# A change to a kernel

A Trainium2 kernel in Tile for eight cores. Each change is traced through the code before it is run; then its result is given, and at the end why.

## The inputs

From the reference program:

~~~python
D_MODEL = 1024
BATCH = 1
SEQ = 2048
DEPTH = 2
DEC_BATCH = 1
DEC_SEQ = 256
PAST_LEN = 128
N_MIXERS = 2
N_ATTN_LAYERS = (DEPTH + 1) // 2
N_FNET_LAYERS = DEPTH // 2
DA_HEADS = 8
DA_HEAD_DIM = D_MODEL // DA_HEADS // 2
DA_V_DIM = 2 * DA_HEAD_DIM
FN_GROUPS = 8
FN_GROUP_DIM = D_MODEL // FN_GROUPS
Q_BLOCK = 128
EPS = 1e-6
SUBLN_EPS = 1e-5
LAMBDA_STD = 0.1
kernel_name = "diffattn_fnet_interleaved_encoder"
_drawn_inputs = setup_float32
def setup_float32(seed: int = 0) -> dict:
    key = jax.random.key(0)
    ks = jax.random.split(key, 16)
    D = D_MODEL
    na, nf = N_ATTN_LAYERS, N_FNET_LAYERS
    nrm = jax.random.normal
    return {
        "x_prompt": nrm(ks[0], (BATCH, SEQ, D), jnp.float32),
        "x_sample": nrm(ks[1], (DEC_BATCH, DEC_SEQ, D), jnp.float32),
        "attn_norm": 1.0 + 0.01 * nrm(ks[2], (na, D), jnp.float32),
        "attn_w_in": nrm(ks[3], (na, D, 4 * D), jnp.float32) * D ** -0.5,
        "attn_lambda_q1": LAMBDA_STD * nrm(ks[4], (na, DA_HEAD_DIM), jnp.float32),
        "attn_lambda_k1": LAMBDA_STD * nrm(ks[5], (na, DA_HEAD_DIM), jnp.float32),
        "attn_lambda_q2": LAMBDA_STD * nrm(ks[6], (na, DA_HEAD_DIM), jnp.float32),
        "attn_lambda_k2": LAMBDA_STD * nrm(ks[7], (na, DA_HEAD_DIM), jnp.float32),
        "attn_subln": 1.0 + 0.01 * nrm(ks[8], (na, DA_V_DIM), jnp.float32),
        "attn_w_out": nrm(ks[9], (na, D, D), jnp.float32) * D ** -0.5,
        "fnet_norm": 1.0 + 0.01 * nrm(ks[10], (nf, D), jnp.float32),
        "fnet_w_in": nrm(ks[11], (nf, D, 2 * D), jnp.float32) * D ** -0.5,
        "fnet_w_out": nrm(ks[12], (nf, D, D), jnp.float32) * D ** -0.5,
        "final_norm": 1.0 + 0.01 * nrm(ks[13], (D,), jnp.float32),
    }
def setup_float32(seed=0):
    import zlib
    import numpy as np
    out = dict(_drawn_inputs(seed))
    spreads = {}
    factors = {'attn_norm': 5.878,
     'attn_lambda_k1': 3.78,
     'attn_lambda_q2': 3.988,
     'attn_subln': 8.0,
     'fnet_norm': 8.0,
     'final_norm': 5.483}
    for name, (base, spread) in spreads.items():
        noise = np.random.default_rng([zlib.crc32(name.encode()), seed]).standard_normal(out[name].shape)
        drawn = base * np.exp(spread * noise) if base else spread * noise
        out[name] = __import__('jax').numpy.asarray(drawn.astype(out[name].dtype))
    for name, factor in factors.items():
        out[name] = (out[name] * factor).astype(out[name].dtype)
    return out
def setup_inputs():
    return {k: jnp.asarray(v).astype(jnp.bfloat16) for k, v in setup_float32(0).items()}
~~~

## The kernel

This version passes the check below. Parts that the changes do not touch are left out, as marked.

~~~python
import numpy as np
import concourse.bass as bass
from concourse import mybir
from concourse.libnrt import PhysicalAddress
from concourse.replica_groups import logical_to_physical_core_id, get_dma_mask_from_physical
F32, F16, BF = mybir.dt.float32, mybir.dt.float16, mybir.dt.bfloat16
ALU = mybir.AluOpType
AF = mybir.ActivationFunctionType
GROUPS = [list(range(8))]
S = 2048
SS = 256
T = S + SS
D = 1024
KT = 8
OWN = 288
def input_shard_spec():
    return {}
def _tables():
# ... lines 19 to 31 left out
    sc = 8.0 / np.sqrt(256.0 * 128.0)
    ds = np.stack([np.cos(a2), -np.sin(a2)], 1) * sc
# ... lines 34 to 45 left out
def _body(tc, ins, outs):
# ... lines 47 to 50 left out
    PSUM = bass.MemoryType.PSUM
# ... lines 52 to 56 left out
        tc.add_manual_dep(dma.ins, inst.ins.name, mybir.DependencyInfo(mybir.DependencyClass.Sync, mybir.DependencyReason.DATA), reason=reason)
    def opened(outs_, sems):
        x = tc.collective(replica_groups=GROUPS, shared_outs=outs_, sems=sems)
        return x, x.__enter__()
    def a2a(cc, k, dst, src):
        inc = cc.remote_dma_broadcast_einops(dst[:], src[:], remote_sem=cc.sems[k], rearrange="R P S F -> S P R F")
        cc.wait_inc(cc.sems[k], inc, acquire=[dst[:]])
    with ExitStack() as es, nc.allow_non_contiguous_dma(reason="small loads"):
        per = es.enter_context(tc.sbuf_pool(name="per", bufs=1))
        att = es.enter_context(tc.sbuf_pool(name="att", bufs=1))
        ones_bf = per.tile([128, 128], BF, name="ones_bf")
# ... lines 68 to 74 left out
        idh = per.tile([128, 128], F16, name="idh")
        idb = per.tile([128, 128], BF, name="idb")
        qT = att.tile([128, T], F16, name="qT")
        kT = att.tile([128, T], F16, name="kT")
        V = att.tile([128, 18, 129], F16, name="V")
        zg = att.tile([128, 18, 128], F16, name="zg")
        bias = att.tile([128, 3968], F16, name="bias")
        xown = per.tile([128, KT, OWN], BF, name="xown")
        slope = per.tile([128, 1], F32, name="slope")
        neglam = per.tile([128, 1], F32, name="neglam")
        gsub = per.tile([128, 1], F32, name="gsub")
        gf = per.tile([128, KT], F32, name="gf")
        gab = per.tile([128, KT], BF, name="gab")
        gfb = per.tile([128, KT], BF, name="gfb")
        gsb = per.tile([128, 1], BF, name="gsb")
        lamv = per.tile([128, 4, 64], BF, name="lamv")
        rc = per.tile([128, 18], F32, name="rc")
        rch = per.tile([128, 18], F32, name="rch")
        rsS = per.tile([128, SS], F32, name="rsS")
        send1 = per.tile([128, 8, OWN], F16, name="send1")
        xw = es.enter_context(tc.sbuf_pool(name="xw", bufs=1))
        xT = xw.tile([128, KT, T], BF, name="xT")
        wg = xw.tile([128, KT, 4, 128], F16, name="wg")
        late = es.enter_context(tc.sbuf_pool(name="late", bufs=1, reuse_waits="tile"))
        wo = late.tile([128, KT, D], BF, name="wo")
        wo_src = ins["attn_w_out"][0].rearrange("(t p) c -> p t c", p=128)
        wi_src = ins["fnet_w_in"][0].rearrange("(t p) c -> p t c", p=128)
        with tc.tile_pool(name="aps", bufs=1, space=PSUM) as ap, tc.sbuf_pool(name="atw", bufs=1, reuse_waits="tile") as aw:
            big = lambda: ap.tile([128, 1024], F32, name="sp", bufs=3)
# ... lines 104 to 110 stand in the diff
            nc.gpsimd.dma_start(out=slope[:], in_=tb["slopes"][bass.ds(pid_g, 1), :, :].rearrange("a p o -> (a p) o"))
            nc.gpsimd.dma_start(out=gab[:], in_=ins["attn_norm"][0].rearrange("(t p) -> p t", p=128))
            for j in (1, 0):
                wbs[j] = load_w(nc.scalar, pid_a, j)
            for o, n in ((0, 256), (256, 256), (512, 512), (1024, 512), (1536, 512)):
                nc.sync.dma_start(out=xT[:, :, o:o + n], in_=xp[0, o:o + n, :], transpose=True)
            pid_s = nc.sync.partition_id()
            wbs[2] = load_w(nc.sync, pid_s, 2)
            nc.sync.dma_start(out=xT[:, :, 2048:2304], in_=xs[0], transpose=True)
            wbs[3] = load_w(nc.sync, pid_s, 3)
            for i, nm in enumerate(("attn_lambda_q1", "attn_lambda_k1", "attn_lambda_q2", "attn_lambda_k2")):
                nc.sync.dma_start(out=lamv[:, i, :], in_=ins[nm][0:1, :].to_broadcast([128, 64]))
# ... lines 123 to 125 left out
            bm = aw.tile([128, 2, 128], F16, name="bm", tag="y", bufs=2)
# ... lines 127 to 131 left out
            nc.gpsimd.memset(V[:, :, 128:129], 1.0)
            warm = aw.tile([128, 512], BF, name="warm", tag="sqj", bufs=2)
            nc.vector.memset(warm[:], 0.0)
            wp = bank()
# ... lines 136 to 139 left out
            qp0 = kq0[:, 512:1024]
            s4s = {}
            sss = {}
            def proj(out, j, o, n, ts=range(KT)):
                for t in ts:
                    nc.tensor.matmul(out, wg[:, t, j, :], xT[:, t, o:o + n], start=t == 0, stop=t == KT - 1)
# ... lines 146 to 152 stand in the diff
                s4 = aw.tile([128, 4, 512], BF, name="s4", tag="pt", bufs=7)
                nc.vector.tensor_add(s4[:, :, :n], sq[:, 0:4, :n], sq[:, 4:8, :n])
                s4s[ci] = s4
            def stat(ci):
                ss = bank()
                for t in range(4):
                    nc.tensor.matmul(ss[:], ones_bf[:], s4s[ci][:, t, :], start=t == 0, stop=t == 3)
                sss[ci] = ss
            def rstd(cis):
                for ci in cis:
                    nc.scalar.activation(rs[:, 512 * ci:512 * ci + 512], sss[ci][:], AF.Ln, scale=1.0 / D, bias=epsx[:, 0:1])
                for ci in cis:
                    nc.scalar.activation(rs[:, 512 * ci:512 * ci + 512], rs[:, 512 * ci:512 * ci + 512], AF.Exp, scale=-0.5)
            def k_out(ci, ps, n=512, r=None):
                o = 512 * ci
                nc.vector.tensor_mul(kT[:, o:o + n], ps, rs[:, o:o + n] if r is None else r)
            def q_out(ci, ps, n=512, r=None):
                o = 512 * ci
                nc.vector.scalar_tensor_tensor(qT[:, o:o + n], ps, -1.0, rs[:, o:o + n] if r is None else r, op0=ALU.mult, op1=ALU.mult)
            def ln(ci):
                nc.scalar.activation(rs[:, 512 * ci:512 * ci + 512], sss[ci][:], AF.Ln, scale=1.0 / D, bias=epsx[:, 0:1])
            def ex(ci):
                nc.scalar.activation(rs[:, 512 * ci:512 * ci + 512], rs[:, 512 * ci:512 * ci + 512], AF.Exp, scale=-0.5)
# ... lines 176 to 180 left out
            squares(0, 0, 512)
            nc.vector.tensor_scalar(bias[:], bias[:], scalar1=slope[:, 0:1], scalar2=None, op0=ALU.mult)
            stat(0)
            squares(1, 512, 512)
# ... lines 185 to 187 left out
            squares(2, 1024, 512)
# ... lines 189 to 193 left out
            k_out(0, kp[0])
            q_out(0, qp0)
            k_out(1, kp[1])
            proj(kp[3], 1, 1536, 512)
            squares(3, 1536, 512)
            ln(2)
            def scores(t, c):
                sps = [big(), big()]
                for h in (0, 512):
                    for m in range(2):
                        k0 = c * 1024 + h
                        nc.tensor.matmul(sps[m][:, h:h + 512], qT[64 * m:64 * m + 64, t * 128:t * 128 + 128],
                                         kT[64 * m:64 * m + 64, k0:k0 + 512], start=True, stop=True)
                return sps
            sps00 = scores(0, 0)
            stat(3)
            ln(3)
# ... lines 211 to 219 stand in the diff
                    MX[t] = aw.tile([128, 2, 2], F32, name="mx", bufs=4)
                mx = MX[t]
                bo = 1920 - 128 * t + c * 1024
                nc.vector.tensor_tensor_reduce(
                    out=SB[t][m][:, c * 1024:c * 1024 + 1024], in0=sp[:], in1=bias[:, bo:bo + 1024], scale=0.125,
                    scalar=3e38 if c == 0 else mx[:, m, 0:1], op0=ALU.add, op1=ALU.min, accum_out=mx[:, m, c:c + 1])
            def softmax(t, m, split=1):
                p = aw.tile([128, 2048], F16, name="p", bufs=3)
                pt = aw.tile([128, 16, 128], F16, name="pt", bufs=7)
                n = 2048 // split
                for i in range(split):
                    nc.scalar.activation(p[:, n * i:n * i + n], SB[t][m][:, n * i:n * i + n], AF.Exp, scale=-1.0, bias=MX[t][:, m, 1:2])
                    nc.sync.dma_start_transpose(out=pt[:, 16 // split * i:16 // split * (i + 1), :], in_=p[:, n * i:n * i + n])
                PT[t, m] = pt
            events = {}
# ... lines 235 to 272 stand in the diff
                def u0():
                    dg = aw.tile([128, 2, 128], F32, name="dg", tag="sqj", bufs=2)
                    nc.gpsimd.tensor_mul(dg[:], idb[:].unsqueeze(1).to_broadcast([128, 2, 128]), rc[:, 16:18].unsqueeze(2).to_broadcast([128, 2, 128]))
                    hold["dg"] = dg
                def u1():
                    rp = bank((128, 256))
                    nc.tensor.matmul(rp[:], ones_f[:], hold["dg"][:].rearrange("p a b -> p (a b)"), start=True, stop=True)
                    nc.scalar.copy(rsS[:], rp[:])
# ... lines 281 to 293 stand in the diff
                    def f():
                        if m == 0 and k0 == 0:
                            OS[t] = bank((128, 2, 129))
                        for kb in range(k0, k0 + 8):
                            nc.tensor.matmul(OS[t][:, m, :], PT[t, m][:, kb, :], V[:, kb, :], start=kb == 0, stop=kb == 15)
                        if m == 1 and k0 == 8:
                            pv_done(t)
                    return f
# ... lines 302 to 315 stand in the diff
                zb = zg[:, g[0]:g[0] + n]
                def c1():
                    r = aw.tile([128, 4, 2], F32, name="r", bufs=2)
                    nc.vector.reciprocal(r[:, :n], O[:, :n, :, 128])
# ... lines 320 to 327 stand in the diff
                        nc.gpsimd.tensor_add(dd[:, :n], pr[:, :n, 0], pr[:, :n, 1])
                        nc.gpsimd.tensor_mul(pr[:, :n, 0], dd[:, :n], dd[:, :n])
                        hold["pr"] = pr
                    hold["dd"] = dd
                def c2():
                    dd = hold["dd"]
                    st = aw.tile([128, 4], F32, name="st", bufs=2)
                    rr = aw.tile([128, 4], F32, name="rr", bufs=2)
                    y = aw.tile([128, 4, 128], F16, name="y", bufs=2)
# ... lines 337 to 350 stand in the diff
                def c3():
# ... lines 352 to 362 stand in the diff
                else:
                    later(1, c1)
                    later(4, c2)
                    later(8, c3)
            def sample_scores():
                SB[16] = aw.tile([128, 2, 2, 256], F32, name="sbS", tag="sb", bufs=4)
                MX[16] = aw.tile([128, 2, 2], F32, name="mx", bufs=4)
                for t in (16, 17):
                    sp = big()
                    for m in range(2):
                        nc.tensor.matmul(sp[:, 512 * m:512 * m + 256], qT[64 * m:64 * m + 64, t * 128:t * 128 + 128],
                                         kT[64 * m:64 * m + 64, 2048:2304], start=True, stop=True)
                    for m in range(2):
                        bo = 1920 - 128 * (t - 16)
                        nc.vector.tensor_tensor_reduce(
                            out=SB[16][:, t - 16, m], in0=sp[:, 512 * m:512 * m + 256], in1=bias[:, bo:bo + 256], scale=0.125,
                            scalar=3e38, op0=ALU.add, op1=ALU.min, accum_out=MX[16][:, t - 16, m:m + 1])
            def sample_softmax():
                p = aw.tile([128, 2, 2, 256], F16, name="pS", tag="p", bufs=3)
                pt = aw.tile([128, 8, 128], F16, name="ptS", tag="pt", bufs=7)
                for t in range(2):
                    for m in range(2):
                        nc.scalar.activation(p[:, t, m], SB[16][:, t, m], AF.Exp, scale=-1.0, bias=MX[16][:, t, m:m + 1])
                nc.sync.dma_start_transpose(out=pt[:], in_=p[:].rearrange("p a b c -> p (a b c)"))
                PT[16] = pt
            def sample_pv_units():
                def mk(t):
                    def f():
                        OS[t] = bank((128, 2, 129))
                        for m in range(2):
                            for kb in range(2):
                                nc.tensor.matmul(OS[t][:, m, :], PT[16][:, 4 * (t - 16) + 2 * m + kb, :], V[:, 16 + kb, :], start=kb == 0, stop=kb == 1)
                        pv_done(t)
                    return f
# ... lines 397 to 403 stand in the diff
                    q.pop(0)()
            def lambdas():
                lj = aw.tile([128, 64], F32, name="lj", tag="sqj", bufs=2)
                ls = aw.tile([128, 2], F32, name="ls")
                for i in range(2):
                    nc.vector.tensor_tensor_reduce(out=lj[:], in0=lamv[:, 2 * i, :], in1=lamv[:, 2 * i + 1, :], scale=1.0, scalar=0.0,
                                                   op0=ALU.mult, op1=ALU.add, accum_out=ls[:, i:i + 1])
                nc.scalar.activation(ls[:], ls[:], AF.Exp)
                nc.vector.tensor_tensor(neglam[:], ls[:, 1:2], ls[:, 0:1], op=ALU.subtract)
                nc.vector.tensor_scalar(neglam[:], neglam[:], scalar1=-0.2, scalar2=None, op0=ALU.add)
            def prelude():
                sc = bank((128, 18))
                for b in range(16):
                    for t in range(4):
                        nc.tensor.matmul(sc[:, b:b + 1], s4s[b // 4][:, t, 128 * (b % 4):128 * (b % 4) + 128], ones_bf[:, 0:1], start=t == 0, stop=t == 3)
                columns(sc, 0, 16)
            def columns(sc, b0, nb):
                nc.vector.tensor_scalar(rc[:, b0:b0 + nb], sc[:, :nb], scalar1=1.0 / D, scalar2=1e-6, op0=ALU.mult, op1=ALU.add)
                nc.gpsimd.tensor_tensor(rc[:, b0:b0 + nb], rc[:, b0:b0 + nb], nhalf[:, 0:nb], op=ALU.pow)
                nc.gpsimd.tensor_scalar(rch[:, b0:b0 + nb], rc[:, b0:b0 + nb], scalar1=0.5, scalar2=None, op0=ALU.mult)
            def prelude_sample():
                sc = bank((128, 2))
                for b in range(2):
                    for t in range(4):
                        nc.tensor.matmul(sc[:, b:b + 1], s4s[4][:, t, 128 * b:128 * b + 128], ones_bf[:, 0:1], start=t == 0, stop=t == 3)
                columns(sc, 16, 2)
            fold_w(nc.vector, 2)
            wsteps = [(wo, wo_src, i, slice(0, D)) for i in range(KT)]
            for t in range(16):
                for s in range(2):
                    h = half[0]
                    sps = sps00 if h == 0 else scores(t, s)
                    for f in events.pop(h, ()):
                        f()
                    for m in range(2):
                        ttr(t, s, m, sps[m])
                    if h == 0:
                        prelude()
# ... lines 442 to 456 stand in the diff
                        lambdas()
                    if h == 19:
                        sample_scores()
                    if h == 16:
                        nc.gpsimd.tensor_copy(xown[:, :, 0:128], xT[:, :, bass.ds(pid_g * 128, 128)])
                        nc.gpsimd.tensor_copy(xown[:, :, 128:256], xT[:, :, bass.ds(pid_g * 128 + 1024, 128)])
                        nc.gpsimd.tensor_copy(xown[:, :, 256:288], xT[:, :, bass.ds(pid_g * 32 + 2048, 32)])
# ... lines 464 to 474 stand in the diff
                    else:
                        run(others, 2 if t < 3 or t in (5, 8) else 1)
# ... lines 477 to 484 stand in the diff
                        f()
                    run(pv_units(t)[2 * m:2 * m + 2], 2)
                    half[0] += 1
            recv1 = att.tile([128, 8, OWN], F16, name="recv1", tag="V")
            x1, c1 = opened([recv1[:]], 1)
            while events:
                for f in events.pop(half[0], ()):
                    f()
                half[0] += 1
            a2a(c1, 0, recv1, send1)
            x1.__exit__(None, None, None)
        _post(tc, ins, outs, es, locals())
def _post(tc, ins, outs, es, env):
    nc = tc.nc
    ENG = mybir.EngineType
    PSUM = bass.MemoryType.PSUM
    names = ("tb", "att", "xw", "late", "wo", "wi", "wi_src", "recv1", "xown", "gf", "ones_bf", "epsx", "nhalf", "idb", "after", "opened", "a2a")
    (tb, att, xw, late, wo, wi, wi_src, recv1, xown, gf, ones_bf, epsx, nhalf, idb, after, opened, a2a) = [env[k] for k in names]
    post = es.enter_context(tc.sbuf_pool(name="post", bufs=1, reuse_waits="tile"))
    dft = post.tile([128, 8, 4, 512], F16, name="dft")
    wf = post.tile([128, KT, D], BF, name="wf")
    csn = post.tile([128, 2, 256], F16, name="csn")
    ny = post.tile([128, 1], F16, name="ny")
    dsm = post.tile([128, 2, 2, 256], F16, name="dsm")
    m32 = post.tile([128, 128], F32, name="m32")
    x2 = post.tile([128, KT, OWN], F32, name="x2")
    x2p = post.tile([128, KT, OWN], BF, name="x2p")
    xg = xw.tile([128, KT, OWN], BF, name="xg", tag="wg")
    send2 = att.tile([128, 8, OWN], F16, name="send2", tag="qT")
    recv2 = att.tile([128, 8, OWN], F16, name="recv2", tag="kT")
# ... lines 515 to 521 stand in the diff
    x2c, c2 = opened([recv2[:]], 1)
    ss = b2()
    for c in range(KT):
        ps = b1()
        for h in range(KT):
            mm = nc.tensor.matmul(ps[:, :OWN], wo[:, h, c * 128:(c + 1) * 128], recv1[:, h, :], start=h == 0, stop=h == KT - 1)
        if c == 0:
# ... lines 529 to 532 left out
            for t in range(0, KT, 4):
                nc.sync.dma_start(out=wi[:, t:t + 4, D:2 * D], in_=wi_src[:, t:t + 4, D:2 * D])
# ... lines 535 to 537 left out
        nc.scalar.activation(xg[:, c, :], x2[:, c, :], AF.Copy, scale=gf[:, c:c + 1])
        sq = post.tile([128, OWN], BF, name="sq2", bufs=3)
        nc.scalar.activation(sq[:], x2[:, c, :], AF.Square)
        if c >= 1:
            nc.tensor.matmul(ss[:, :OWN], ones_bf[:], sqp[:], start=c == 1, stop=False)
        sqp = sq
        o, i = parity(x2p[:, c], x2[:, c])
        for two in range(2):
            nc.gpsimd.tensor_copy(o[:, two], i[:, two])
        nc.gpsimd.tensor_copy(x2p[:, c, 256:288], x2[:, c, 256:288])
# ... lines 548 to 550 left out
    def proj(c):
        ps = b1()
        for t in range(KT):
            mm = nc.tensor.matmul(ps[:, :OWN], wi[:, t, c * 128:(c + 1) * 128], xg[:, t, :], start=t == 0, stop=t == KT - 1)
        return ps, mm
    ups = []
    for g in range(8):
        ups.append(proj(g)[0])
        if g == 0:
            nc.tensor.matmul(ss[:, :OWN], ones_bf[:], sqp[:], start=False, stop=True)
            nc.scalar.activation(lnp[:], ss[:, :OWN], AF.Ln, scale=1.0 / D, bias=epsx[:, 0:1])
            nc.scalar.activation(r2[:], lnp[:], AF.Exp, scale=-0.5)
# ... lines 563 to 565 left out
    def zproj(g):
        ps, mm = proj(8 + g)
        zn = post.tile([128, OWN], F16, name="zn", bufs=3)
        nc.vector.tensor_mul(zn[:], ps[:, :OWN], r2[:])
        th = post.tile([128, OWN], F16, name="th", bufs=3)
        nc.scalar.activation(th[:], zn[:], AF.Tanh, scale=0.5)
        o, i = parity(sz[:, g], th)
        _, j = parity(sz[:, g], zn)
        nc.vector.scalar_tensor_tensor(o, i, 1.0, j, op0=ALU.add, op1=ALU.mult)
        nc.vector.scalar_tensor_tensor(sz[:, g, 256:288], th[:, 256:288], 1.0, zn[:, 256:288], op0=ALU.add, op1=ALU.mult)
    for g in range(3):
        zproj(g)
    s3e = post.tile([128, 8, 160], BF, name="s3e")
    s3o = post.tile([128, 8, 128], BF, name="s3o")
    r3e = post.tile([128, 8, 160], BF, name="r3e")
    r3o = post.tile([128, 8, 128], BF, name="r3o")
    XA = post.tile([128, 2, 8, 256], F16, name="XA")
    XS = post.tile([128, 2, 256], F16, name="XS")
    us = post.tile([128, 256], F16, name="us")
    q = post.tile([128, 2, 512], F32, name="q")
    x3c, c3 = opened([r3e[:], r3o[:]], 2)
    nc.gpsimd.tensor_copy(us[:].rearrange("p (r i) -> p r i", r=8), recv2[:, :, 256:288])
    def group_dft(f):
        for R in range(0, 8, 2):
            xa = b1((128, 2, 256))
            for i in range(2):
                mm = nc.tensor.matmul(xa[:, i, :], recv2[:, R + i, 0:128], csn[:, 0, :], start=True, stop=False, skip_group_check=True)
                nc.tensor.matmul(xa[:, i, :], recv2[:, R + i, 128:256], csn[:, f, :], start=False, stop=True, skip_group_check=True)
            if R % 4:
                nc.scalar.copy(XA[:, f, R:R + 2], xa[:])
# ... lines 596 to 598 left out
    def seq_dft(par, misc):
# ... lines 600 to 603 left out
        nc.scalar.copy(q[:, par, :], Q[:])
# ... lines 605 to 617 left out
    for h in range(2):
        dd = nc.sync.dma_start(out=wf[:, 4 * h:4 * h + 4, :], in_=ins["fnet_w_out"][0].rearrange("(t p) c -> p t c", p=128)[:, 4 * h:4 * h + 4, :])
        after(dd, mm, "after the second exchange")
    xa = b1((128, 2, 256))
    for f in range(2):
        nc.tensor.matmul(xa[:, f, :], us[:, 128 * f:128 * f + 128], csn[:, 0, :], start=True, stop=True, skip_group_check=True)
    nc.scalar.copy(XS[:], xa[:])
    zproj(3)
    misc = b1()
    n = 0
    for t in range(2):
        for j in range(2):
            nc.tensor.matmul(misc[:, 0:256], XS[:, t, 128 * j:128 * j + 128], dsm[:, t, j, :], start=n == 0, stop=n == 3)
            n += 1
    for R in range(8):
        nc.tensor.matmul(misc[:, 256:257], XA[:, 0, R, 0:128], ny[:], start=R == 0, stop=R == 7, skip_group_check=True)
# ... lines 634 to 649 stand in the diff
    nc.sync.dma_start(out=fg[:], in_=ins["final_norm"][None, :].to_broadcast([128, D]))
    fgS = post.tile([128, 256], BF, name="fgS")
# ... lines 652 to 661 stand in the diff
    sts = [post.tile([128, 3], F32, name="fst%d" % i) for i in range(3)]
    def final_mm(i):
# ... lines 664 to 680 stand in the diff
        pS[0] = ps
        for j in range(4):
            for c in range(2):
                nc.tensor.matmul(ps[32 * j:32 * j + 32, 128 * c:128 * c + 128], x2p[:, 2 * j + c, 256:288], idb[:], start=c == 0, stop=False,
                                 skip_group_check=True, tile_position=(0, 32 * j))
        for g in range(8):
            for j in range(4):
                nc.tensor.matmul(ps[32 * j:32 * j + 32, 0:256], gz[:, g, 256:288], wf[:, g, 256 * j:256 * j + 256], start=False, stop=g == 7,
                                 skip_group_check=True, tile_position=(0, 32 * j))
        junk = post.tile([128, 512], BF, name="junk", bufs=2)
        nc.scalar.activation(junk[:, 0:256], ps[:, 0:256], AF.Square, accum_out=sts[2][:, 0:1])
    def sample_norm():
        ps, st = pS[0], sts[2]
        nc.tensor.matmul(ps[:, 384:385], m32[:], st[:, 0:1], start=True, stop=True, skip_group_check=True)
# ... lines 695 to 705 stand in the diff
            phys = lambda r: logical_to_physical_core_id(arm.logical - rank + r, node)
# ... lines 707 to 718 stand in the diff
    gate(256, 32, r3e, 128)
    final_mm(0)
    sample_mm()
    gate(128, 128, r3o, 0)
    final_norm(0)
    send(0)
    sample_norm()
    send(1)
    final_mm(1)
    final_norm(1)
    send(2)
    x4c.__exit__(None, None, None)
    op = outs[0][0].rearrange("(h r i two) d -> two h i r d", h=2, r=8, two=2)
# ... lines 732 to 743 stand in the diff
~~~

## The check

Each version is built for the chip and then run in the instruction-level simulator with its race detector on. The run must end, and the outputs must be finite and agree with the reference within bounds. A version can fail by a data race, a semaphore race, a deadlock, NaN or inf, wrong values, a read of memory that it has not written, or a refusal by the build. The simulator fills memory that was never written with NaN and refuses most reads of bytes that still belong to an earlier tile. Tile gives a tile its slot at its first write; tiles of one tag take their slots in the order in which the code first writes them, while other ready work may be reordered; a deadlock over slots is found when the kernel is built. The race detector takes semaphore waits and drains, with what follows from them, as order. Queue order serves between TensorE's matmuls and transposes, except in the row-tile case below; on another engine it does not order a compute instruction's write after an earlier compute instruction's read, whatever the distance. It also counts as data races, when nothing orders them, two engines on one PSUM bank and 32-partition quadrant, reads included; two matmuls from different row tiles of one tiling mode into one bank and quadrant; and two Pool instructions in which different Q7 cores both read or both write the same 16 partitions, the cores being counted from each operand's start partition. A wait on an engine's compute instruction covers its earlier compute instructions. Most reads of SBUF or PSUM bytes last written under another tensor's name are refused, padding included.

## Change 1, to the kernel above

~~~diff
--- before.py
+++ after.py
@@ -104,7 +104,7 @@
             bank = lambda shape=(128, 512), dt=F32: ap.tile(list(shape), dt, name="ob", bufs=2)
             rs = aw.tile([128, S], F32, name="rs")
             def load_w(eng, pid, j):
-                wb = aw.tile([128, KT, 128], BF, name="wb%d" % j, tag="raw", bufs=3)
+                wb = aw.tile([128, KT, 128], BF, name="wb%d" % j, tag="ost", bufs=2)
                 eng.dma_start(out=wb[:], in_=w_in[0, :, bass.ds(pid * 128 + j * 1024, 128)].rearrange("(t p) c -> p t c", p=128))
                 return wb
             wbs = {}
@@ -146,7 +146,7 @@
             def fold_w(eng, j):
                 eng.tensor_mul(wg[:, :, j, :], wbs[j][:], gab[:].unsqueeze(2).to_broadcast([128, KT, 128]))
             def squares(ci, o, n):
-                sq = aw.tile([128, KT, 512], BF, name="sq", tag="sb", bufs=4)
+                sq = aw.tile([128, KT, n], BF, name="sq%d" % n, tag="sb" if n == 512 else "p", bufs=4 if n == 512 else 3)
                 nc.vector.tensor_mul(sq[:, 0:4, :n], xT[:, 0:4, o:o + n], xT[:, 0:4, o:o + n])
                 nc.scalar.activation(sq[:, 4:7, :n], xT[:, 4:7, o:o + n], AF.Square)
                 nc.gpsimd.tensor_mul(sq[:, 7, :n], xT[:, 7, o:o + n], xT[:, 7, o:o + n])
@@ -211,9 +211,9 @@
             ex(2)
             ex(3)
             PT, OS, SB, MX, ost = {}, {}, {}, {}, {}
-            groups = [[0, 1, 2, 3], [4, 5, 6, 7], [8, 9, 10], [16, 17], [11], [12], [13], [14], [15]]
+            groups = [[0, 1, 2, 3], [4, 5, 6, 7], [8, 9, 10], [16, 17], [11, 12, 13], [14], [15]]
             group_of = {t: g for g in groups for t in g}
-            TAIL = (11, 12, 13, 14, 15)
+            TAIL = (11, 14, 15)
             def ttr(t, c, m, sp):
                 if t not in SB:
                     SB[t] = [aw.tile([128, 2048], F32, name="sb", bufs=4) for _ in range(2)]
@@ -235,38 +235,47 @@
             def later(n, f):
                 events.setdefault(half[0] + n, []).append(f)
             half = [0]
+            pend = []
+            def evac(f):
+                if 6 <= half[0] < 32:
+                    pend.append(f)
+                else:
+                    f()
             def vz_units(kind, blks):
                 hold = {}
                 nb, b0 = len(blks), blks[0]
                 j = 2 if kind == "v" else 3
                 def unit(i):
                     if i == 0:
-                        hold["ps"] = bank((128, 4, 128))
+                        hold["ps"] = bank((128, 2, 128))
                     b = blks[i]
                     for t in range(KT):
                         nc.tensor.matmul(hold["ps"][:, i, :], xT[:, t, b * 128:b * 128 + 128], wg[:, t, j, :], start=t == 0, stop=t == KT - 1)
                     if i == nb - 1:
-                        raw = aw.tile([128, 4, 128], F32, name="raw", bufs=3)
-                        nc.scalar.copy(raw[:, :nb], hold["ps"][:, :nb])
-                        sc = rc[:, b0:b0 + nb].unsqueeze(2).to_broadcast([128, nb, 128])
-                        if kind == "v":
-                            later(1, lambda: nc.gpsimd.tensor_mul(V[:, b0:b0 + nb, 0:128], raw[:, :nb], sc))
-                        else:
-                            th = aw.tile([128, 4, 128], F16, name="th", bufs=2)
-                            for k in range(nb):
-                                nc.scalar.activation(th[:, k], hold["ps"][:, k], AF.Tanh, scale=rch[:, b0 + k:b0 + k + 1])
-                            def rest():
-                                nc.gpsimd.tensor_mul(raw[:, :nb], raw[:, :nb], sc)
-                                nc.gpsimd.tensor_mul(th[:, :nb], th[:, :nb], raw[:, :nb])
-                                nc.gpsimd.tensor_add(zg[:, b0:b0 + nb], th[:, :nb], raw[:, :nb])
-                            later(1, rest)
+                        evac(drain)
+                def drain():
+                    ps = hold["ps"]
+                    raw = aw.tile([128, 2, 128], F32, name="raw", bufs=4)
+                    nc.scalar.copy(raw[:, :nb], ps[:, :nb])
+                    sc = rc[:, b0:b0 + nb].unsqueeze(2).to_broadcast([128, nb, 128])
+                    if kind == "v":
+                        later(1, lambda: nc.gpsimd.tensor_mul(V[:, b0:b0 + nb, 0:128], raw[:, :nb], sc))
+                    else:
+                        th = aw.tile([128, 2, 128], F16, name="th", bufs=3)
+                        for k in range(nb):
+                            nc.scalar.activation(th[:, k], ps[:, k], AF.Tanh, scale=rch[:, b0 + k:b0 + k + 1])
+                        def rest():
+                            nc.gpsimd.tensor_mul(raw[:, :nb], raw[:, :nb], sc)
+                            nc.gpsimd.tensor_mul(th[:, :nb], th[:, :nb], raw[:, :nb])
+                            nc.gpsimd.tensor_add(zg[:, b0:b0 + nb], th[:, :nb], raw[:, :nb])
+                        later(1, rest)
                 return lambda: [unit(i) for i in range(nb)]
             def q_units(ci):
                 def unit(h):
                     ps = bank((128, 256))
                     o = 512 * ci + 256 * h
                     proj(ps[:], 0, o, 256)
-                    nc.vector.scalar_tensor_tensor(qT[:, o:o + 256], ps[:], -1.0, rs[:, o:o + 256], op0=ALU.mult, op1=ALU.mult)
+                    evac(lambda: nc.vector.scalar_tensor_tensor(qT[:, o:o + 256], ps[:], -1.0, rs[:, o:o + 256], op0=ALU.mult, op1=ALU.mult))
                 return [lambda: unit(0), lambda: unit(1)]
             def sample_kq_units():
                 hold = {}
@@ -281,13 +290,13 @@
                 def u2():
                     ps = bank((128, 256))
                     proj(ps[:], 1, 2048, 256)
-                    k_out(4, ps[:], 256, rsS[:])
+                    evac(lambda: k_out(4, ps[:], 256, rsS[:]))
                 def u3():
                     ps = bank((128, 256))
                     proj(ps[:], 0, 2048, 256)
-                    q_out(4, ps[:], 256, rsS[:])
-                later(3, u0)
-                later(5, u1)
+                    evac(lambda: q_out(4, ps[:], 256, rsS[:]))
+                later(6, u0)
+                later(8, u1)
                 return [u2, u3]
             def pv_units(t):
                 def mk(m, k0):
@@ -302,14 +311,16 @@
                 return [mk(m, k0) for m in range(2) for k0 in (0, 8)]
             def pv_done(t):
                 g = group_of[t]
-                if t in TAIL:
+                if t in (14, 15):
                     group_done(g, OS[t][:].unsqueeze(1))
                     return
-                if t == g[0]:
-                    ost[g[0]] = aw.tile([128, 4, 2, 129], F32, name="ost", bufs=2)
-                nc.scalar.copy(ost[g[0]][:, t - g[0]], OS[t][:])
-                if t == g[-1]:
-                    group_done(g, ost[g[0]])
+                def drain():
+                    if t == g[0]:
+                        ost[g[0]] = aw.tile([128, 4, 2, 129], F32, name="ost", bufs=2)
+                    nc.scalar.copy(ost[g[0]][:, t - g[0]], OS[t][:])
+                    if t == g[-1]:
+                        group_done(g, ost[g[0]])
+                evac(drain)
             def group_done(g, O):
                 n = len(g)
                 hold = {}
@@ -320,8 +331,10 @@
                     nc.vector.tensor_scalar(r[:, :n, 1], r[:, :n, 1], scalar1=neglam[:, 0:1], scalar2=None, op0=ALU.mult)
                     dd = aw.tile([128, 4, 128], F32, name="dd", bufs=2)
                     if g[0] in TAIL:
-                        nc.vector.tensor_scalar(dd[:, 0], O[:, 0, 0, 0:128], scalar1=r[:, 0, 0:1], scalar2=None, op0=ALU.mult)
-                        nc.vector.scalar_tensor_tensor(dd[:, 0], O[:, 0, 1, 0:128], r[:, 0, 1:2], dd[:, 0], op0=ALU.mult, op1=ALU.add)
+                        for i in range(n):
+                            nc.vector.tensor_scalar(dd[:, i], O[:, i, 0, 0:128], scalar1=r[:, i, 0:1], scalar2=None, op0=ALU.mult)
+                        for i in range(n):
+                            nc.vector.scalar_tensor_tensor(dd[:, i], O[:, i, 1, 0:128], r[:, i, 1:2], dd[:, i], op0=ALU.mult, op1=ALU.add)
                     else:
                         pr = aw.tile([128, 4, 2, 128], F32, name="pr", bufs=1)
                         nc.gpsimd.tensor_mul(pr[:, :n], O[:, :n, :, 0:128], r[:, :n].unsqueeze(3).to_broadcast([128, n, 2, 128]))
@@ -337,14 +350,16 @@
                     hold["y"] = y
                     if g[0] in TAIL:
                         sqj = aw.tile([128, 128], F32, name="sqj", bufs=2)
-                        nc.vector.tensor_tensor_reduce(out=sqj[:], in0=dd[:, 0], in1=dd[:, 0], scale=1.0 / 128, scalar=1e-5,
-                                                       op0=ALU.mult, op1=ALU.add, accum_out=st[:, 0:1])
+                        for i in range(n):
+                            nc.vector.tensor_tensor_reduce(out=sqj[:], in0=dd[:, i], in1=dd[:, i], scale=1.0 / 128, scalar=1e-5,
+                                                           op0=ALU.mult, op1=ALU.add, accum_out=st[:, i:i + 1])
                     else:
                         nc.vector.tensor_reduce(st[:, :n], hold["pr"][:, :n, 0], axis=mybir.AxisListType.X, op=ALU.add)
                         nc.vector.tensor_scalar(st[:, :n], st[:, :n], scalar1=1.0 / 128, scalar2=1e-5, op0=ALU.mult, op1=ALU.add)
                     nc.gpsimd.tensor_tensor(rr[:, :n], st[:, :n], nhalf[:, :n], op=ALU.pow)
                     if g[0] in TAIL:
-                        nc.vector.scalar_tensor_tensor(y[:, 0], dd[:, 0], rr[:, 0:1], zb[:, 0], op0=ALU.mult, op1=ALU.mult)
+                        for i in range(n):
+                            nc.vector.scalar_tensor_tensor(y[:, i], dd[:, i], rr[:, i:i + 1], zb[:, i], op0=ALU.mult, op1=ALU.mult)
                     else:
                         nc.gpsimd.tensor_mul(dd[:, :n], dd[:, :n], rr[:, :n].unsqueeze(2).to_broadcast([128, n, 128]))
                         nc.gpsimd.tensor_mul(y[:, :n], dd[:, :n], zb)
@@ -352,11 +367,13 @@
                     yp = bank((128, 4, 128), F16)
                     for i in range(n):
                         nc.tensor.transpose(yp[:, i], hold["y"][:, i], idh[:])
-                    if g[0] >= 16:
-                        nc.scalar.activation(send1[:, :, 256:288], yp[:, 0:2].rearrange("p a (b c) -> p (a b) c", c=32), AF.Copy, scale=gsub[:, 0:1])
-                    else:
-                        half, r0 = (0, g[0]) if g[0] < 8 else (128, g[0] - 8)
-                        nc.scalar.activation(send1[:, r0:r0 + n, half:half + 128], yp[:, :n], AF.Copy, scale=gsub[:, 0:1])
+                    def drain():
+                        if g[0] >= 16:
+                            nc.scalar.activation(send1[:, :, 256:288], yp[:, 0:2].rearrange("p a (b c) -> p (a b) c", c=32), AF.Copy, scale=gsub[:, 0:1])
+                        else:
+                            half_, r0 = (0, g[0]) if g[0] < 8 else (128, g[0] - 8)
+                            nc.scalar.activation(send1[:, r0:r0 + n, half_:half_ + 128], yp[:, :n], AF.Copy, scale=gsub[:, 0:1])
+                    evac(drain)
                 if g[0] in TAIL:
                     later(1, lambda: (c1(), c2()))
                     later(2, c3)
@@ -397,7 +414,7 @@
                 return [mk(16), mk(17)]
             vu = [vz_units("v", [b, b + 1]) for b in range(0, 18, 2)]
             zu = [vz_units("z", [b, b + 1]) for b in range(0, 18, 2)]
-            others = vu + q_units(1) + zu[0:2] + sample_kq_units() + q_units(2) + zu[2:4] + q_units(3) + zu[4:6] + zu[8:9] + zu[6:8]
+            others = vu[:8] + q_units(1) + zu[0:2] + q_units(2) + vu[8:] + sample_kq_units() + zu[2:4] + q_units(3) + zu[4:6] + zu[8:9] + zu[6:8]
             pvq = []
             def run(q, k):
                 for _ in range(min(k, len(q))):
@@ -442,15 +459,19 @@
                         k_out(2, kp[2])
                         k_out(3, kp[3])
                         run(others, 3)
-                        squares(4, 2048, 256)
                         nc.gpsimd.tensor_copy(idb[:], idh[:])
                         fold_w(nc.gpsimd, 3)
                         nc.gpsimd.tensor_copy(gf[:], gfb[:])
                         nc.gpsimd.tensor_scalar(gsub[:], gsb[:], scalar1=0.4, scalar2=None, op0=ALU.mult)
-                    if h == 1:
+                    if h == 2:
+                        squares(4, 2048, 256)
+                    if h == 4:
                         prelude_sample()
                     if t > 0:
                         softmax(t - 1, s)
+                    late_, pend[:] = pend[:], []
+                    for f in late_:
+                        f()
                     if h == 21:
                         sample_softmax()
                     if h == 3:
@@ -464,11 +485,11 @@
                     if s and t >= 2 and wsteps:
                         tl, src, i, cols = wsteps.pop(0)
                         nc.sync.dma_start(out=tl[:, i, cols], in_=src[:, i, cols])
-                    if h == 28:
+                    if h == 29:
                         assert not others
                         wi = xw.tile([128, KT, 2 * D], BF, name="wi", tag="xT")
-                    if h >= 28:
-                        i = 2 * (h - 28)
+                    if h in (29, 30):
+                        i = 2 * (h - 29)
                         nc.sync.dma_start(out=wi[:, i:i + 2, 0:D], in_=wi_src[:, i:i + 2, 0:D])
                     if t >= 3 and s == 0:
                         run(pv_units(t - 3), 4)
@@ -477,8 +498,13 @@
                     if h == 23:
                         run(sample_pv_units(), 2)
                     half[0] += 1
+            for f in pend:
+                f()
+            half[0] = 32
             softmax(15, 0, 2)
             softmax(15, 1, 2)
+            for i in (4, 6):
+                nc.sync.dma_start(out=wi[:, i:i + 2, 0:D], in_=wi_src[:, i:i + 2, 0:D])
             for t, ms in ((13, (0, 1)), (14, (0, 1)), (15, (0, 1))):
                 for m in ms:
                     for f in events.pop(half[0], ()):
@@ -515,7 +541,7 @@
     sz = att.tile([128, 8, OWN], F16, name="sz", tag="zg")
     pp = es.enter_context(tc.tile_pool(name="pps", bufs=1, space=PSUM))
     b1 = lambda shape=(128, 512): pp.tile(list(shape), F32, name="b1", bufs=4)
-    b2 = lambda: pp.tile([128, D], F32, name="b2", bufs=2)
+    b2 = lambda: pp.tile([128, 512], F32, name="b2", bufs=4)
     def parity(dst, src):
         return (dst[:, 0:256].rearrange("p (two h i) -> p two h i", two=2, h=2),
                 src[:, 0:256].rearrange("p (h i two) -> p two h i", h=2, two=2))
@@ -634,16 +660,17 @@
     nc.scalar.copy(s3e[:, :, 128:160], misc[:, 0:256].rearrange("p (r i) -> p r i", r=8))
     seq_dft(0, misc)
     a2a(c3, 0, r3e, s3e)
+    for g in range(4, 8):
+        zproj(g)
     group_dft(1)
     seq_dft(1, None)
     a2a(c3, 1, r3o, s3o)
     x3c.__exit__(None, None, None)
-    for g in range(4, 8):
-        zproj(g)
     gz = att.tile([128, 8, OWN], BF, name="gz", tag="qT")
     Y = att.tile([128, 2, D], BF, name="Y", tag="bias")
     YS = post.tile([128, 256], BF, name="YS")
-    G = [late.tile([128, 8, D], BF, name="G0", tag="wo"), xw.tile([128, 8, D], BF, name="G1", tag="xT")]
+    wbuf = late.tile([128, 8, D], BF, name="wbuf", tag="wo")
+    xbuf = xw.tile([128, 8, D], BF, name="xbuf", tag="xT")
     GS = post.tile([128, 8, 256], BF, name="GS")
     fins = []
     fg = post.tile([128, D], BF, name="fg")
@@ -652,10 +679,10 @@
     for j in range(4):
         nc.sync.dma_start(out=fgS[32 * j:32 * j + 32, :], in_=ins["final_norm"][None, 256 * j:256 * j + 256].to_broadcast([32, 256]))
     def residual(i):
-        ps = b2()
+        pair = [b2(), b2()]
         for c in range(KT):
-            nc.tensor.matmul(ps[:, c * 128:(c + 1) * 128], x2p[:, c, 128 * i:128 * i + 128], idb[:], start=c % 4 == 0, stop=False, skip_group_check=True)
-        fins.append(ps)
+            nc.tensor.matmul(pair[c // 4][:, c % 4 * 128:c % 4 * 128 + 128], x2p[:, c, 128 * i:128 * i + 128], idb[:], start=c % 4 == 0, stop=False, skip_group_check=True)
+        fins.append(pair)
     def gate(lo, n, r3, c0):
         for h in range(2):
             nc.vector.tensor_mul(gz[:, 4 * h:4 * h + 4, lo:lo + n], r3[:, 4 * h:4 * h + 4, c0:c0 + n], sz[:, 4 * h:4 * h + 4, lo:lo + n])
@@ -664,17 +691,17 @@
         ps = fins[i]
         for h in range(2):
             for g in range(8):
-                nc.tensor.matmul(ps[:, h * 512:h * 512 + 512], gz[:, g, 128 * i:128 * i + 128], wf[:, g, h * 512:h * 512 + 512],
+                nc.tensor.matmul(ps[h][:], gz[:, g, 128 * i:128 * i + 128], wf[:, g, h * 512:h * 512 + 512],
                                  start=False, stop=g == 7, skip_group_check=True)
             junk = post.tile([128, 512], BF, name="junk", bufs=2)
-            nc.scalar.activation(junk[:], ps[:, h * 512:h * 512 + 512], AF.Square, accum_out=sts[i][:, h:h + 1])
+            nc.scalar.activation(junk[:], ps[h][:], AF.Square, accum_out=sts[i][:, h:h + 1])
     def final_norm(i):
         ps, st = fins[i], sts[i]
         nc.vector.tensor_add(st[:, 0:1], st[:, 0:1], st[:, 1:2])
         nc.vector.tensor_scalar(st[:, 0:1], st[:, 0:1], scalar1=1.0 / D, scalar2=1e-6, op0=ALU.mult, op1=ALU.add)
         nc.gpsimd.tensor_tensor(st[:, 2:3], st[:, 0:1], nhalf[:, 0:1], op=ALU.pow)
         for h in range(2):
-            nc.vector.scalar_tensor_tensor(Y[:, i, 512 * h:512 * h + 512], ps[:, 512 * h:512 * h + 512], st[:, 2:3], fg[:, 512 * h:512 * h + 512], op0=ALU.mult, op1=ALU.mult)
+            nc.vector.scalar_tensor_tensor(Y[:, i, 512 * h:512 * h + 512], ps[h][:], st[:, 2:3], fg[:, 512 * h:512 * h + 512], op0=ALU.mult, op1=ALU.mult)
     pS = [None]
     def sample_mm():
         ps = b1()
@@ -695,11 +722,11 @@
         nc.vector.tensor_scalar(st[:, 1:2], ps[:, 384:385], scalar1=1e-6, scalar2=None, op0=ALU.add)
         nc.gpsimd.tensor_tensor(st[:, 2:3], st[:, 1:2], nhalf[:, 0:1], op=ALU.pow)
         nc.vector.scalar_tensor_tensor(YS[:], ps[:, 0:256], st[:, 2:3], fgS[:], op0=ALU.mult, op1=ALU.mult)
-    whole = [G[0], GS, G[1]]
-    srcs = [Y[:, 0, :], YS[:], Y[:, 1, :]]
-    dsts = [lambda r: G[0][:, r, :], lambda r: GS[:, r, :], lambda r: G[1][:, r, :]]
-    x4c, c4 = opened([w[:] for w in whole], 3)
+    parts = [(Y[:, 0, :], wbuf), (YS[:], GS), (Y[:, 1, :], xbuf)]
+    whole = [wbuf, GS, xbuf]
+    x4c, c4 = opened([w[:] for w in whole], 6)
     def send(k):
+        src, G = parts[k]
         for arm in tc.SwitchCoreId([ENG.Pool], n=128):
             rank = arm.logical % 8
             node = int(arm) // 128
@@ -707,12 +734,13 @@
             if rank != 0:
                 dst = phys(0)
                 pa = PhysicalAddress.from_phys(dst, node_id=node)
-                c4.remote_dma(dsts[k](rank), srcs[k], remote_sem=c4.sems[k], pid=pa.pnc, routing_id=pa.rid,
+                c4.remote_dma(G[:, rank, :], src, remote_sem=c4.sems[2 * k + rank // 4], pid=pa.pnc, routing_id=pa.rid,
                               dma_engine_mask=get_dma_mask_from_physical(arm.pa.phys, dst))
             else:
                 if k == 0:
                     c4.wait_entry_barrier(synchronizes=[w[:] for w in whole])
-                c4.wait_inc(c4.sems[k], sum(bin(get_dma_mask_from_physical(phys(r), arm.pa.phys)).count("1") for r in range(1, 8)), acquire=[whole[k][:]])
+                for i, rs_ in enumerate((range(1, 4), range(4, 8))):
+                    c4.wait_inc(c4.sems[2 * k + i], sum(bin(get_dma_mask_from_physical(phys(r), arm.pa.phys)).count("1") for r in rs_), acquire=[G[:, rs_[0]:rs_[-1] + 1, :]])
     residual(0)
     residual(1)
     gate(0, 128, r3e, 0)
@@ -732,12 +760,13 @@
     osm = outs[1][0].rearrange("(r t) (j c) -> j t r c", r=8, j=4)
     with tc.If(nc.sync.partition_id() == 0):
         for k in range(3):
-            if k == 1:
-                for j in range(4):
-                    nc.sync.dma_start(out=osm[j, :, 0, :], in_=YS[32 * j:32 * j + 32, :])
-                    nc.sync.dma_start(out=osm[j, :, 1:8, :], in_=GS[32 * j:32 * j + 32, 1:8, :])
-            else:
-                i = k // 2
-                for h in range(2):
-                    nc.sync.dma_start(out=op[i, h, :, 0, :], in_=Y[64 * h:64 * h + 64, i, :])
-                    nc.sync.dma_start(out=op[i, h, :, 1:8, :], in_=G[i][64 * h:64 * h + 64, 1:8, :])
+            src, G = parts[k]
+            for r0, r1 in ((0, 1), (1, 4), (4, 8)):
+                if k == 1:
+                    for j in range(4):
+                        v = slice(32 * j, 32 * j + 32)
+                        nc.sync.dma_start(out=osm[j, :, r0:r1, :], in_=G[v, r0:r1, :] if r0 else YS[v].unsqueeze(1))
+                else:
+                    for h in range(2):
+                        v = slice(64 * h, 64 * h + 64)
+                        nc.sync.dma_start(out=op[k // 2, h, :, r0:r1, :], in_=G[v, r0:r1, :] if r0 else Y[v, k // 2, :].unsqueeze(1))
~~~

### Trace

1. Hunks in order.
   - `load_w`: tag "raw" (3) becomes "ost" (2).
   - `squares`: the 256-wide case moves to tag "p".
   - `groups`/`TAIL`: 11, 12, 13 become one group.
   - `pend`/`evac`: PSUM drains of `vz_units`, `q_units`, `u2`, `u3`, `pv_done` and `c3` are put off. `raw` and `th` halve in size, with 4 and 3 slots.
   - `later(6, u0)`, `later(8, u1)`; `others` reordered; `squares(4)` at h 2, `prelude_sample` at h 4.
   - `wi` starts at h 29, its rows 4 to 7 after the loop.
   - `b2` becomes one bank with 4 slots; `residual`, `final_mm`, `final_norm` use pairs.
   - `zproj(4..7)` moves before `group_dft(1)`.
   - The last gather gets six semaphores and split output stores.

2. Do four weight tiles fit two "ost" slots without a cycle? First writes go wbs[1], wbs[0], wbs[2], wbs[3]. The third waits for a fold of an earlier one, which needs only that load and `gab`, a GpSimd-queue load. The sync loads behind it, among them the sample part of `xT`, read at h 2, and `lamv`, read at h 3, are needed by no fold of 1 or 0. Those folds are in left-out lines. `fold_w(nc.vector, 2)` precedes the loop and `fold_w(nc.gpsimd, 3)` is at h 0, so both slots are free before `ost[0]` at h 7.

3. Space: `raw` goes from 3 × 2048 to 4 × 1024 bytes, `th` from 2 × 1024 to 3 × 512. An "ost" slot of 4128 bytes holds a `wb` of 2048. `sq256` is 8·256·2 = 4096 bytes, the size of `p`. Nothing grows here.

4. `sq256` and `s4s[4]`: at h 2 `squares(4, 2048, 256)` stands before `softmax(0, 0)`, so `sq256` is the first "p" tile. In "pt" (7 slots), `s4` 0 to 4 take five, h 2 and 3 take two, and h 4 to 7 take those of `s4` 0 to 3, read by `prelude` at h 0. The slot of `s4s[4]` is wanted at h 8 and was last read at h 4. All its reads stay below column 256, where it was written.

5. Running `others` by hand: indices 0–7 `vu`, 8–9 q1, 10–11 z, 12–13 q2, 14 `vu[8]`, 15–16 `u2`, `u3`, 17–18 z, 19–20 q3, 21–25 z. h 0 takes 0–4, h 1 to h 5 two each up to 14. From t = 3 only odd h run: h 7 takes 15, h 9 takes 16, h 11 17–18, h 13 19, h 15 20, h 17 21–22, h 19 23, h 21 24, h 23 25. Thus `assert not others` at h 29 holds.

6. Does `u2` at h 7 read `rsS` before `u1` writes it at h 8? Its matmul is issued at h 7, but `evac(lambda: k_out(4, ps[:], 256, rsS[:]))` sees half 7 and appends to `pend`. At h 8 `events.pop(h, ())` runs `u1` first; the flush `for f in late_` comes after `softmax`. So `rsS` is written before `k_out` is issued. `u0` at h 6 reads `rc[:, 16:18]`, written at h 4, and `idb`, written at h 0.

7. Other late values. q1 is issued at h 2 and 3 at once, needed at h 8. q2 is at h 4 and 5, needed at h 16. q3 is issued at h 13 and 15, drained at h 14 and 16, needed at h 24. Sample q and k are drained by h 10, needed at h 19. `vu[8]` is drained at h 5 and multiplied at h 6, needed at h 23. V blocks 0–15 are issued by h 2 and multiplied by h 3, while the first PV is at h 6. No consumer precedes its writer.

8. Two "ob" slots with delayed drains: could a third bank wait in a cycle? The worst point is h 23: index 25 holds one bank, `OS[16]` a second, and `OS[17]` needs a third. It waits for the z drain flushed at h 24, an ACT copy and tanh into `raw` and `th`. On ACT, `softmax(11, 0)` comes before it and depends on `ttr` of h 22, not on `OS[17]`. The `raw` slots were released by Pool work of earlier h. At h 12 a `yp` would likewise wait only for ACT drains. For vector evacuations, at h 8 the pending `k_out` bank plus `rp` make two, and `rp` is copied at once. No drain needs the bank that waits on it.

9. The five `raw` tiles of h 0 against four slots: the fifth waits for `tensor_mul(V...)` issued at h 1, which needs the first `raw` and `rc` from `prelude`, not the fifth tile. This closes.

10. Group tiles. Group 0: `ost` h 7, c1 14, c2 17, c3 21. Group 4: done at flush 21, c1 22, c2 25, c3 29. Sample: flush 24, c1 25, c2 28, c3 32. Group 8: flush 27, c1 28, c2 31, c3 35. `pr` has one slot; at 25 and 28 the earlier group's c2 was registered before the next c1, so its reads come first. `y`: 25–29, 28–32, 31–35, then 34, two at a time. `ost`: [8] from 23, [16] from 24 to 25, [11] from 29. Two slots suffice.

11. The tail. `pv_done(13)` runs at half 33, `evac` immediate. Group [11, 12, 13] has c1 and c2 at 34, c3 at 35; its loops run i = 0, 1, 2 over written parts of `ost[11]`, and Pool touches no PSUM there. `send1[:, 3:6, 128:256]` gets blocks 11–13. At 35 the banks are `OS[14]` and each `yp` in turn, each drained at once. [14] and [15] still read `OS` on VectorE only. Does a drain get lost? The loop over `pend` after h 31 runs any remainder before half 32 events.

12. `wi`: first write at h 29, after the last `xT` matmul at h 23 and the `xown` copies at h 16. Rows 0–1, 2–3, then 4–5 and 6–7 cover all eight.

13. PSUM in `_post`: four `b1` and four `b2` single banks make eight. `ss` is read by Ln long before the fourth residual bank. In `residual`, `start=c % 4 == 0` now opens each of two separate banks, and `final_mm` adds with start=False to the same columns. By the Trainium skill (PSUM), a first matmul clears its whole bank's bits on the quadrants it writes; each bank has one such group, so nothing is wiped. Uses of `b2` inside left-out lines cannot be tested; `nc.scalar.copy(q[:, par, :], Q[:])` shows a 512-wide operand.

14. `zproj(4..7)` earlier needs `wi`, `xg`, `r2`, all complete; `sz` is read only by `gate`. Its banks are released by `zn`.

15. The gather. Ranks 1–3 raise sems 2k and ranks 4–7 sems 2k+1 (`rank // 4`). Rank 0 waits for the mask sums over `range(1, 4)` and `range(4, 8)`, acquiring G[:, 1:4] and G[:, 4:8]. Six indices 0–5 match `opened(..., 6)`. Stores read 1:4 and 4:8, exactly the acquired parts; column 0 comes from `Y` or `YS`, with shapes [64, 1, 1024] and [32, 1, 256] matching the destinations. The Trainium skill on DMA says only the full count shows that data landed, and warns about transfers sharing a semaphore; here each wait is for the sum of all its senders, so a partial fill cannot satisfy it.

16. `xbuf` (tag "xT") follows `wi`, last read in `zproj(7)`; `wbuf` follows `wo`. `wait_entry_barrier` still synchronizes all three tiles.

17. No fault was found. The riskiest new access is `k_out(4, ...)` reading `rsS` from a unit that runs one half before `u1`; the flush after `events.pop` closes it. Next is the third bank at h 23, closed by an ACT drain independent of it. The remaining doubt is builder scheduling over slots and the left-out folds. The forecast is a pass.

Verdict before the run: it passes the check (chance of passing: 80 in 100).

### Result

The version passed the check.

## Why change 1 passed

A near version deadlocked:

~~~text
concourse.bass_interp.DeadlockException: Deadlock detected!
Tile sq_556 (needed by I-559, InstTensorTensor from kernel.py::152) is waiting for a slot of tag 'sb' of pool 'atw' (bufs=4); all of that tag's slots are held by sb_318, sb_319, sb_551, sb_552.
Tile ob_625 (needed by I-626, InstMatmult from kernel.py::145) is waiting for a slot of tag 'ob' (without tag= or offset=, a tile's tag is its name) of pool 'aps' (bufs=2); all of that tag's slots are held by ob_566, ob_585.
If the tiles on a line above must be live at the same time, raise bufs= for their tag or give some of them another tag.
[cut]
~~~

From that version to this one:

~~~diff
--- before.py
+++ after.py
@@ -147,5 +147,5 @@
                 eng.tensor_mul(wg[:, :, j, :], wbs[j][:], gab[:].unsqueeze(2).to_broadcast([128, KT, 128]))
             def squares(ci, o, n):
-                sq = aw.tile([128, KT, 512], BF, name="sq", tag="sb", bufs=4)
+                sq = aw.tile([128, KT, n], BF, name="sq%d" % n, tag="sb" if n == 512 else "p", bufs=4 if n == 512 else 3)
                 nc.vector.tensor_mul(sq[:, 0:4, :n], xT[:, 0:4, o:o + n], xT[:, 0:4, o:o + n])
                 nc.scalar.activation(sq[:, 4:7, :n], xT[:, 4:7, o:o + n], AF.Square)
@@ -415,5 +415,5 @@
             vu = [vz_units("v", [b, b + 1]) for b in range(0, 18, 2)]
             zu = [vz_units("z", [b, b + 1]) for b in range(0, 18, 2)]
-            others = vu + q_units(1) + zu[0:2] + q_units(2) + sample_kq_units() + zu[2:4] + q_units(3) + zu[4:6] + zu[8:9] + zu[6:8]
+            others = vu[:8] + q_units(1) + zu[0:2] + q_units(2) + vu[8:] + sample_kq_units() + zu[2:4] + q_units(3) + zu[4:6] + zu[8:9] + zu[6:8]
             pvq = []
             def run(q, k):
~~~

The place most easily broken is the slot of `sq` in `squares(4, 2048, 256)` at h 2. By then `ttr` has given `SB[0]` and `SB[1]` two tiles each, which fills the four slots of tag "sb". In code order the `Exp` reads that free `SB[0]` come later: `softmax(0, 0)` after `squares` in h 2, `softmax(0, 1)` in h 3.

The near version drew `sq` from that tag. Its message says `sq_556` waits while `sb_318`, `sb_319`, `sb_551`, `sb_552` hold all slots; these are the tiles of `SB[0]` and `SB[1]`, the only tiles so named that the printed code writes before this call. The instruction it names, at line 152, is the Pool multiply of `squares`. Likely the `Square` stood ahead of the freeing `Exp` on ScalarE, and PSUM copies behind it left `ob_566` and `ob_585` undrained; the message is cut.

The cure is `tag="sb" if n == 512 else "p"`: no `p` tile precedes h 2, so `sq256` takes a free slot. In the kernel before change 1, `squares(4, 2048, 256)` ran at h 0, when `SB[1]` had no slot.

The other hunk puts `vu[8:]` after `q_units(2)`, so its multiply falls at h 6, after `prelude_sample` writes `rc[:, 16:18]` at h 4. In the near order it would fall at h 3; that fault was not run.

The rule that a slot is taken at the first write comes from the check's text, and the list of holders from the message; a slot is released once all accesses to its tile are done.

On a chip. No chip run of this version is shown, and a pass in the simulator leaves that open.

The trace in hindsight. The forecast was right. Step 4 decided it: `sq256` is the first "p" tile, so it waits for no softmax; the step did not say that "sb" would be full at h 2. Step 7 placed the multiply of `vu[8]` at h 6, and step 6 the write of `rc[:, 16:18]` at h 4, which closes the second hunk.

Step 8 is false in "At h 12 a `yp` would likewise wait": group 0 is done at the h 13 flush, and its `c3`, the first to take a `yp`, runs at h 21, as step 10 has it. Step 8 also falls short in tying `softmax(11, 0)` to `ttr` of h 22: its `Exp` also reads columns 1024 to 2047 and `MX[11][:, 0, 1:2]`, which `ttr` writes at h 23. That `ttr` still stands ahead of `OS[17]` in the code, so the conclusion holds.

Step 2 rested partly on left-out folds, and step 13 left the hidden uses of `b2` open. The build and run settle both, and the bank wait at h 23, for this simulator.

To carry over. When a tile's first write is moved later in a software pipeline, list the tiles holding its tag at the new place and, if they fill its slots, check that the reads that free one of them come earlier in the code, or at least do not wait for that write or for anything behind it. Check also that each unit reading a value computed by the moved work still runs after it.
